# A change to a kernel

A Trainium2 kernel in raw Bass. Each change is traced through the code before it is run; then its result is given, and at the end why.

## The inputs

From the reference program:

~~~python
D_MODEL = 2048
BATCH = 1
SEQ = 256
DEPTH = 2
CHUNK = 64
Q_BLOCK = 128
N_A = DEPTH // 2
N_B = DEPTH - N_A
CONV_E = D_MODEL
CONV_WIDTH = 31
DIFF_HEADS = 8
DIFF_HEAD_DIM = 128
DIFF_QK = DIFF_HEADS * 2 * DIFF_HEAD_DIM
DIFF_V = DIFF_HEADS * 2 * DIFF_HEAD_DIM
EPS = 1e-6
DEPTH_2 = 1
SB_HEADS = 8
SB_HEAD_DIM = 128
SB_WIDTH = SB_HEADS * SB_HEAD_DIM
MLA_HEADS = 8
MLA_NOPE_DIM = 128
MLA_ROPE_DIM = 64
MLA_QK_DIM = MLA_NOPE_DIM + MLA_ROPE_DIM
MLA_V_DIM = 128
MLA_WIDTH = MLA_HEADS * MLA_V_DIM
Q_LORA_RANK = 512
KV_LORA_RANK = 256
ROPE_THETA = 10000.0
D_MIX = SB_WIDTH + MLA_WIDTH
IN_SPLITS = (SB_WIDTH, SB_WIDTH, SB_WIDTH, SB_WIDTH,
             Q_LORA_RANK, KV_LORA_RANK, MLA_ROPE_DIM, MLA_WIDTH)
D_IN = sum(IN_SPLITS)
_drawn_inputs = setup_inputs
def setup_inputs(seed=0):
    out = dict(first_inputs(seed))
    for name, value in second_inputs(seed + 1).items():
        if name != "x":
            out[name + "_2"] = value
    return out
def setup_inputs(seed=0):
    import zlib
    import numpy as np
    out = dict(_drawn_inputs(seed))
    spreads = {}
    factors = {'a_norm_g': 3.519,
     'a_ln_g': 4.238,
     'a_ln_b': 4.827,
     'kv_norm_g': 4.303,
     'k_norm_g': 5.376,
     'b_norm_g': 4.44,
     'b_q_norm_g': 5.962,
     'b_lambda': 4.225,
     'b_subln_g': 21.717,
     'q_norm_w_2': 30.462,
     'kv_norm_w_2': 19.667,
     'pre_norm_w_2': 2.962,
     'post_norm_w_2': 49.4}
    for name, (base, spread) in spreads.items():
        noise = np.random.default_rng([zlib.crc32(name.encode()), seed]).standard_normal(out[name].shape)
        drawn = base * np.exp(spread * noise) if base else spread * noise
        out[name] = __import__('jax').numpy.asarray(drawn.astype(out[name].dtype))
    for name, factor in factors.items():
        out[name] = (out[name] * factor).astype(out[name].dtype)
    return out
~~~

## The kernel

This version passes the check below. Parts that the changes do not touch are left out, as marked.

~~~python
import math
import numpy as np
import concourse.bass as bass
from concourse import mybir
from contextlib import ExitStack
F32 = mybir.dt.float32
F32R = mybir.dt.float32r
ACT = mybir.ActivationFunctionType
ALU = mybir.AluOpType
AX = mybir.AxisListType
P = 128
SEQ = 256
TT = SEQ // P
D = 2048
KT = D // P
NC = 512
# ... lines 17 to 19 left out
DH = 128
ROT = 64
HEADS = 8
LAM_INIT = 0.8 - 0.6 * math.exp(-0.3 * (2 - 1))
MASKED = -1e30
# ... lines 25 to 41 left out
C_Z, C_OUT, C_K, C_V, C_Q, C_ZB, C_OUTB = 8, 12, 16, 20, 24, 28, 32
C_CQ, C_CKV, C_QUP, C_KVUP, C_SBQ, C_SBK, C_SBV, C_MG, C_SG, C_OUT2 = 36, 37, 38, 42, 46, 48, 50, 52, 54, 56
NCH = len(CHUNKS)
UNITS = [(c, i) for c in range(NCH) for i in range(len(CHUNKS[c][3]) // 2)]
FIRST = [next(u for u, (c, _) in enumerate(UNITS) if c == n) for n in range(NCH)] + [len(UNITS)]
# ... lines 47 to 53 left out
for u in range(NU):
    if not WHOLE[u]:
        SPLIT_NO[u] = len(SPLITS)
# ... lines 57 to 62 stand in the diff
    T_EVENTS += [(f"k{j}", "copy"), (f"b{j + 1}", "lo")]
T_EVENTS += [("k3", "copy")] + [(f"q{j}", "copy") for j in range(4)] + [(f"og{j}", "mul0") for j in range(4)]
T_EVENTS += [(f"v{j}", "lo") for j in range(4)] + [("cq", "lo"), ("ckv", "lo")]
# ... lines 66 to 68 left out
T_EVENTS = [(n, "lo" if k == "mul0" else k) for n, k in T_EVENTS]
T_NO = {n: i for i, (n, _) in enumerate(T_EVENTS)}
# ... lines 71 to 78 stand in the diff
ROWS = {}
for name, n in (("a_norm_g", 16), ("a_ln_g", 16), ("a_ln_b", 16), ("a_dw_b", 16), ("kv_norm_g", 16),
# ... lines 81 to 103 left out
def hybrid_program(nc, t, out):
    with ExitStack() as ctx:
        def sb(name, shape, dt=F32):
            return ctx.enter_context(nc.sbuf_tensor(name, shape, dt))
        S = {n: ctx.enter_context(nc.semaphore(n)) for n in SEMS}
        x_res = sb("x_res", [P, TT, D])
        hi = {"A": sb("actA_hi", [P, KT, SEQ], F32R), "B": sb("actB_hi", [P, KT, SEQ], F32R)}
        lo = {"A": sb("actA_lo", [P, KT, SEQ], F32R), "B": sb("actB_lo", [P, KT, SEQ], F32R)}
# ... lines 112 to 114 left out
        stage = sb("stage", [P, 2, TT, NC])
        heads_out = sb("heads_out", [P, 4, TT, 2 * DH])
        work = sb("work", [P, 2, 384])
        probs_t = sb("probs_t", [P, 384])
        ident = sb("ident", [P, P])
        strict = sb("strict", [P, P])
# ... lines 121 to 127 stand in the diff
        pos_i = sb("pos_i", [P, TT], mybir.dt.int32)
        aux = sb("aux", [P, 14592])
        PS = ctx.enter_context(nc.psum_tensor("PS", [P, 8, NC], F32))
# ... lines 131 to 142 left out
        k_t = view(0, KT, SEQ)
        q_t = view(KT * SEQ, KT, SEQ)
        vals = view(2 * KT * SEQ, TT, D)
        H8 = HEADS * SEQ
        qn_t, kn_t, qr_t = view(0, HEADS, SEQ), view(H8, HEADS, SEQ), view(2 * H8, HEADS, SEQ)
        v_mla, sq_t, sk_t = view(3 * H8, TT, HEADS * DH), view(4 * H8, HEADS, SEQ), view(5 * H8, HEADS, SEQ)
        v_sb, kr_t = view(6 * H8, TT, HEADS * DH), view(7 * H8, SEQ)
# ... lines 150 to 155 left out
        def small(n):
            cursor[0] += n
            return st[:, cursor[0] - n:cursor[0]]
        root = {n: dict(ss=small(k), v=small(k), ln=small(k), y=small(k), t=small(k), r=small(k))
                for n, k in RS}
        k_scale = {f"{m}{j}": small(8) for m in "kq" for j in range(4)}
        cq_scale, ckv_scale = small(2), small(2)
        qk_gain, sub_gain = small(1), small(2)
        lam_sums, lam_exps, neg_lam = small(2), small(2), small(1)
# ... lines 165 to 171 stand in the diff
            return gains[:, r + i:r + i + 1]
        def act_hi(which, k):
            return hi[which][:, k, :]
        def chunk_bank(c, tok, w=None):
# ... lines 176 to 179 left out
            return PS[:, 4 + i, :].rearrange("p (c s) -> p c s", c=2)
        def chunk_done(eng, c):
# ... lines 182 to 189 stand in the diff
            for j in range(4):
# ... lines 191 to 193 left out
            for u, (c, i) in enumerate(UNITS):
# ... lines 195 to 204 left out
                if u == FIRST[C_SG]:
                    sp.wait_ge(S["m_out"], HEADS)
# ... lines 207 to 215 left out
        def _(pool):
            chain = nc.gpsimd
            chain.memset(ident[:, :], 0.0)
            chain.memset(strict[:, :], 1.0)
# ... lines 220 to 233 stand in the diff
                                base=0, pattern=[[1, P]], channel_multiplier=-1)
            chain.affine_select(out=after[:, :], in_=after[:, :], compare_op=ALU.is_gt, fill=0.0,
                                base=0, pattern=[[-1, P]], channel_multiplier=1).then_inc(S["consts_ready"], 1)
        @block.scalar
        def _(act):
            n_chain = [0]
            def link(ins):
# ... lines 241 to 246 stand in the diff
                act.dma_start(dst, src).then_inc(S["rows_loaded"], 16)
            for name, (r, n) in ROWS.items():
                src = t[name]
                src = src[0, :] if len(src.shape) == 2 else src
# ... lines 251 to 271 left out
            def hi_parts(name, which, k0, gain_name, n=4, g0=None):
                transposed(act, name)
                for i in range(n):
                    g = gain(gain_name, (k0 if g0 is None else g0) + i)
                    ins = nc.scalar.activation(act_hi(which, k0 + i), bank_pair(i // 2)[:, i % 2, :],
                                               ACT.Copy, scale=g)
# ... lines 278 to 283 stand in the diff
                    .then_inc(S["guess_ready"], 1)
            def squares_of_rows(name):
                for tok in range(TT):
                    ins = nc.scalar.activation(junk, x_res[:, tok, :], ACT.Square,
                                               accum_out=root[name]["ss"][:, tok:tok + 1])
                    if tok == 0:
                        link(ins)
                ins.then_inc(S["sumsq_ready"], 1)
            def squares_of_chunk(c, w, name, scale):
                for tok in range(TT):
                    ins = nc.scalar.activation(work[:, :, :].rearrange("p a b -> p (a b)")[:, 0:w],
                                               chunk_bank(c, tok, w), ACT.Square,
                                               scale=scale[:, tok:tok + 1],
                                               accum_out=root[name]["ss"][:, tok:tok + 1])
                    if tok == 0:
# ... lines 299 to 304 stand in the diff
                                               scale=scale[:, tok:tok + 1])
                if last:
                    ins.then_inc(S["chunk_read_act"], 1)
                return ins
# ... lines 309 to 313 left out
            def stage_at(i):
                return lambda tok: stage[:, i, tok, :]
            r_x, r_x1, r_x2 = root["x"]["r"], root["x1"]["r"], root["x2"]["r"]
# ... lines 317 to 328 left out
            guess("x")
            act.wait_ge(S["lam_in"], 1)
            nc.scalar.activation(lam_exps, lam_sums, ACT.Exp).then_inc(S["lam_exp"], 1)
            act.wait_ge(S["angle_ready"], 1)
# ... lines 333 to 338 stand in the diff
                    act.wait_ge(S["x_scale_ready"], 1)
                    if j:
                        act.wait_ge(S["y_ready"], j)
                    evacuate(c - 1, stage_at(0), ACT.Copy, r_x)
# ... lines 343 to 351 left out
                if u == 84:
                    guess("ln")
                if u == 85:
                    act.wait_ge(S["moments_full"], 1)
                    nc.scalar.activation(moments.rearrange("p a b -> p (a b)"), PS[:, 6, :], ACT.Copy)\
# ... lines 357 to 362 stand in the diff
                                                   scale=gain("a_ln_g", k), bias=gain("a_ln_b", k))
                    ins.then_inc(S["silu_ready"], 1)
                if u in (73, 80, 90, 96):
                    j = (73, 80, 90, 96).index(u)
# ... lines 367 to 390 left out
                for m, c0, dst, scale in (("k", C_K, k_t, 1.0), ("q", C_Q, q_t, qk_gain)):
                    if s == 0 and c0 < c <= c0 + 4:
# ... lines 393 to 404 left out
                        ins.then_inc(S["sumsq_ready"], 1)
                        guess(f"{m}{j}")
                    if s == 2 and c0 < c <= c0 + 4:
                        j = c - c0 - 1
                        copy_pairs(f"{m}{j}", lambda i: dst[:, 4 * j + 2 * i:4 * j + 2 * i + 2, :], scale)
# ... lines 410 to 448 stand in the diff
                                                   ACT.Copy, scale=sub_gain[:, i % 2:i % 2 + 1])
                        if i % 2:
                            ins.then_inc(S["t_hi_ready"], 1)
                if s == 1 and C_OUTB < c <= C_CQ:
# ... lines 453 to 485 left out
                if s == 0 and C_QUP < c <= C_KVUP:
# ... lines 487 to 492 left out
                    ins.then_inc(S["chunk_read_act"], 1)
# ... lines 494 to 500 left out
                if s == 0 and C_KVUP < c <= C_SBQ:
# ... lines 502 to 516 left out
                    ins.then_inc(S["chunk_read_act"], 1)
# ... lines 518 to 520 left out
                for m, c0, dst, scale in (("sq", C_SBQ, sq_t, float(DH ** -0.5)), ("sk", C_SBK, sk_t, 1.0)):
                    if s == 0 and c0 < c <= c0 + 2:
                        j = c - c0 - 1
                        transposed(act, f"ku{j + 2}" if m == "sq" else f"sq{j}")
                        evacuate(c - 1, stage_at(j), ACT.Copy, r_x2)
                    if s == 2 and c0 < c <= c0 + 2:
                        j = c - c0 - 1
                        copy_pairs(f"{m}{j}", lambda i: dst[:, 4 * j + 2 * i:4 * j + 2 * i + 2, :], scale)
# ... lines 529 to 540 stand in the diff
                    if b == 2:
                        act.wait_ge(S["m_pt"], h + 1)
                        nc.scalar.activation(probs_t[:, :], PS[:, 7, 0:384], ACT.Copy)\
                            .then_inc(S["m_pt_copied"], 1)
                    if b == 3:
                        act.wait_ge(S["m_out"], h + 1)
                        nc.scalar.activation(qn_t[:, h, :], PS[:, 6, 0:SEQ], ACT.Copy)\
                            .then_inc(S["m_out_copied"], 1)
                for m, c0, k0 in (("mg", C_MG, 8), ("sg", C_SG, 0)):
                    if s == 0 and c0 < c <= c0 + 2:
# ... lines 551 to 556 stand in the diff
                        for i in range(2):
                            act.wait_ge(S["t_multiplied"], MUL_NO[f"{m}{j}"] * 2 + i + 1)
# ... lines 559 to 565 stand in the diff
                        link(nc.scalar.activation(work[:, 0, :], PS[:, 6, 0:384], ACT.Abs))
                        link(nc.scalar.activation(work[:, 0, :], work[:, 0, :], ACT.Exp, scale=-1.0))
                        nc.scalar.activation(work[:, 0, :], work[:, 0, :], ACT.Ln, bias=1.0)\
                            .then_inc(S["s_soft"], 1)
                    if b == 2:
                        act.wait_ge(S["s_logit"], h + 1)
                        nc.scalar.activation(work[:, 0, :], probs_t[:, :], ACT.Exp).then_inc(S["s_weight"], 1)
# ... lines 573 to 576 left out
                if s == 0 and c > C_OUT2:
                    j = c - C_OUT2 - 1
                    chunk_done(act, c - 1)
                    for tok in range(TT):
                        ins = nc.scalar.activation(work[:, :, :].rearrange("p a b -> p (a b)")[:, 0:NC],
                                                   chunk_bank(c - 1, tok), ACT.Square,
                                                   accum_out=y_sums[:, 4 * tok + j:4 * tok + j + 1])
# ... lines 584 to 588 left out
            for tok in range(TT):
                ins = nc.scalar.activation(work[:, :, :].rearrange("p a b -> p (a b)")[:, 0:NC],
                                           chunk_bank(NCH - 1, tok), ACT.Square,
                                           accum_out=y_sums[:, 4 * tok + 3:4 * tok + 4])
# ... lines 593 to 597 left out
        def _(dve):
            n_chain = [0]
            V = nc.vector
            def note(ins):
                n_chain[0] += 1
                ins.then_inc(S["dve_chain"], 1)
                return n_chain[0]
            def link(ins):
                dve.wait_ge(S["dve_chain"], note(ins))
# ... lines 607 to 618 left out
            def lo_parts(which, k0, g, n=4, whole=False):
                for i in range(n):
                    if i % 2 == 0:
                        hi_bank()
                    ins = V.scalar_tensor_tensor(lo[which][:, k0 + i, :], bank_pair(i // 2)[:, i % 2, :], g(i),
                                                 hi[which][:, k0 + i, :].bitcast(F32), ALU.mult, ALU.subtract)
                    if whole:
                        ins = V.tensor_scalar(x_t[:, k0 + i, :], bank_pair(i // 2)[:, i % 2, :], g(i), None,
                                              ALU.mult)
                ins.then_inc(S["lo_ready"], 1)
# ... lines 629 to 640 left out
            def variance(name, scale, wait=True):
                if wait:
                    dve.wait_ge(S["sumsq_ready"], SS_NO[name] + 1)
                V.tensor_scalar(root[name]["v"], root[name]["ss"], scale, EPS, ALU.mult, ALU.add)\
                    .then_inc(S["var_ready"], 1)
            def refine(name):
                r = root[name]
                dve.wait_ge(S["guess_ready"], RS_NO[name] + 1)
                link(V.tensor_tensor(r["t"], r["y"], r["y"], ALU.mult))
                link(V.tensor_tensor(r["t"], r["t"], r["v"], ALU.mult))
                link(V.tensor_scalar(r["t"], r["t"], -0.5, 1.5, ALU.mult, ALU.add))
                return V.tensor_tensor(r["r"], r["y"], r["t"], ALU.mult)
# ... lines 653 to 665 left out
            V.tensor_reduce(lam_sums, lam_prod, AX.X, ALU.add).then_inc(S["lam_in"], 1)
# ... lines 667 to 670 left out
            dve.wait_ge(S["dve_chain"], n)
# ... lines 672 to 691 left out
            refine("x").then_inc(S["x_scale_ready"], 1)
# ... lines 693 to 696 left out
            link(V.tensor_tensor(rope[:, 3, :, :], rope[:, 3, :, :], rope[:, 3, :, :], ALU.mult))
            link(V.tensor_scalar(rope[:, 3, :, :], rope[:, 3, :, :], -2.0, 1.0, ALU.mult, ALU.add))
            sin_t, cos_t = rope[:, 2, :, :], rope[:, 3, :, :]
            r_x1, r_x2 = root["x1"]["r"], root["x2"]["r"]
            tap_list = [(k + i, tap) for k in range(0, KT, 2) for tap in range(TAPS) for i in range(2)]
            tap_at = [0]
            tap_done = {}
            def convolve(j, n):
                end = min(tap_at[0] + n, (j + 1) * 4 * TAPS)
                for k, tap in tap_list[tap_at[0]:end]:
                    src = y_pad[:, k, tap:tap + SEQ]
                    if tap == 0:
                        ins = V.tensor_scalar(conv[:, k, :], src, taps[:, k, 0:1], gain("a_dw_b", k),
                                              ALU.mult, ALU.add)
                    else:
                        dve.wait_ge(S["dve_chain"], tap_done[k])
# ... lines 713 to 719 left out
            def scale_heads(c, j, m):
                name = f"{m}{j}"
                dve.wait_ge(S["sumsq_ready"], SS_NO[name] + 1)
                for tok in range(TT):
                    n = note(V.tensor_reduce(root[name]["ss"][:, 4 * tok:4 * tok + 4],
                                             stage[:, j % 2, tok, :].rearrange("p (h d) -> p h d", h=4),
                                             AX.X, ALU.add))
                dve.wait_ge(S["dve_chain"], n)
                variance(name, 1.0 / DH, wait=False)
# ... lines 729 to 733 left out
                dve.wait_ge(S["dve_chain"], n)
                for tok in range(TT):
                    sc = k_scale[name][:, 4 * tok:4 * tok + 4].unsqueeze(2).to_broadcast([P, 4, DH])
# ... lines 737 to 749 stand in the diff
                co = cos_t.unsqueeze(2).to_broadcast(shape)
                si = sin_t.unsqueeze(2).to_broadcast(shape)
# ... lines 752 to 758 left out
            for u, (c, s) in enumerate(UNITS):
# ... lines 760 to 775 left out
                if u == 84:
# ... lines 777 to 779 left out
                    dve.wait_ge(S["dve_chain"], n)
                    V.tensor_scalar(root["ln"]["v"], mv[:, 1:4:2], 1.0, EPS, ALU.mult, ALU.add)\
# ... lines 782 to 804 left out
                if u == FIRST[C_K] + 2:
                    variance("x1", 1.0 / D)
                    refine("x1").then_inc(S["x1_scale_ready"], 1)
                if s == 4 and C_K <= c < C_V:
                    lo_parts("B", 4 * (c - C_K), gain_of("b_norm_g", 4 * (c - C_K)))
                if s == 0 and C_K < c <= C_V:
                    if c == C_K + 1:
                        dve.wait_ge(S["x1_scale_ready"], 1)
# ... lines 813 to 829 stand in the diff
                        for tok, (f, e) in enumerate(((0, 128), (128, 384))):
                            n = note(V.tensor_scalar(work[:, 1, f:e], work[:, 1, f:e], neg_r[:, tok:tok + 1],
                                                     None, ALU.mult))
                        dve.wait_ge(S["dve_chain"], n)
                        for tok, (f, e) in enumerate(((0, 128), (128, 384))):
                            ins = V.scalar_tensor_tensor(work[:, 0, f:e], work[:, 0, f:e],
# ... lines 836 to 860 stand in the diff
                    lo_parts("B", 4 * (c - C_OUTB - 1), gain_of("pre_norm_w_2", 4 * (c - C_OUTB - 1)))
                if u == FIRST[C_CQ] + 2:
                    variance("x2", 1.0 / D)
                    refine("x2").then_inc(S["x2_scale_ready"], 1)
                if u == FIRST[C_CKV]:
                    variance("cq", 1.0 / 512)
                    link(refine("cq"))
                    V.tensor_tensor(cq_scale, root["cq"]["r"], r_x2, ALU.mult).then_inc(S["cq_scale"], 1)
                if u == FIRST[C_CKV] + 2:
                    lo_parts("A", 0, gain_of("q_norm_w_2", 0))
                if u == FIRST[C_QUP]:
                    variance("ckv", 1.0 / 256)
                    link(refine("ckv"))
                    V.tensor_tensor(ckv_scale, root["ckv"]["r"], r_x2, ALU.mult).then_inc(S["ckv_scale"], 1)
# ... lines 875 to 880 left out
                if s == 0 and C_QUP < c <= C_KVUP:
                    j = c - C_QUP - 1
                    dve.wait_ge(S["chunk_read_act"], acts_up_to(c - 1))
                    tmp = [rope[:, i, :, :] for i in (4, 5, 0, 1)]
                    for h in range(2):
                        a = qu_stage[:, j % 2, :, h * 192 + DH:h * 192 + DH + ROT].unsqueeze(2)
                        ins = rotate(a, 1, (tmp[2 * h].unsqueeze(2), tmp[2 * h + 1].unsqueeze(2)))
# ... lines 888 to 902 stand in the diff
                        dve.wait_ge(S["m_exp"], h + 1)
                        link(V.reciprocal(recips[:, 0:2], sums[:, 0:2]))
                        for tok, (f, e) in enumerate(((0, 128), (128, 384))):
# ... lines 906 to 908 left out
                for m, c0, k0 in (("mg", C_MG, 8), ("sg", C_SG, 0)):
                    if s == 2 and c0 < c <= c0 + 2:
                        j = c - c0 - 1
# ... lines 912 to 918 stand in the diff
                        a = a.rearrange("p (b n) -> p b n", n=P)[:, 0:3:2, :]
                        return V.tensor_tensor(a, a, strict[:, :].unsqueeze(1).to_broadcast([P, 2, P]), ALU.mult)
                    if b == 1:
# ... lines 922 to 924 left out
                        mask_strict(work[:, 1, :]).then_inc(S["s_keep"], 1)
                    if b == 2:
# ... lines 927 to 930 left out
                        mask_strict(work[:, 0, :]).then_inc(S["s_masked"], 1)
# ... lines 932 to 935 left out
            link(V.tensor_reduce(root["post"]["ss"], y_sums.rearrange("p (t j) -> p t j", t=TT), AX.X, ALU.add))
            variance("post", 1.0 / D, wait=False)
# ... lines 938 to 941 left out
                    V.scalar_tensor_tensor(a, a, root["post"]["r"][:, tok:tok + 1],
                                           x_res[:, tok, j * NC:(j + 1) * NC], ALU.mult, ALU.add)\
                        .then_inc(S["final_ready"], 1)
        @block.tensor
        def _(pe):
            T = nc.tensor
# ... lines 948 to 958 left out
            def transpose_chunk(name, src, n=4):
                t_free(name)
                for i in range(n):
                    for tok in range(TT):
# ... lines 963 to 968 stand in the diff
                return lambda tok, i: x_res[:, tok, j * NC + i * P:j * NC + (i + 1) * P]
# ... lines 970 to 991 left out
            def products(u):
                c, i = UNITS[u]
                _, _, w, kts, which, k_first = CHUNKS[c]
                if i == 0 and c >= 2:
# ... lines 996 to 998 left out
                    else:
                        pe.wait_ge(S["chunk_read_act" if c - 2 not in B_CHUNKS else "y_ready"],
                                   acts_up_to(c - 2) if c - 2 not in B_CHUNKS else (c - 1) // 2)
                pe.wait_ge(S["lo_ready"], LO_NO[source[c, kts[2 * i + 1]]] + 1)
                first, last = i == 0, i == len(kts) // 2 - 1
# ... lines 1004 to 1011 left out
                else:
# ... lines 1013 to 1015 left out
                    for kk in range(2):
                        k = k_first + kts[2 * i + kk]
                        for tok in range(TT):
                            ah = hi[which][:, k, tok * P:(tok + 1) * P]
                            al = lo[which][:, k, tok * P:(tok + 1) * P]
                            bank = chunk_bank(c, tok)
# ... lines 1022 to 1035 left out
            for u, (c, s) in enumerate(UNITS):
# ... lines 1037 to 1061 left out
                if u in (89, 91, 93, 97):
                    j = (89, 91, 93, 97).index(u)
                    pe.wait_ge(S["chunk_read_act"], acts_up_to(C_Z + j))
# ... lines 1065 to 1069 left out
                for m, c0 in (("k", C_K), ("q", C_Q)):
                    if s == 2 and c0 < c <= c0 + 4:
                        j = c - c0 - 1
                        pe.wait_ge(S["chunk_read_dve"], j + 1 + (4 if m == "q" else 0))
# ... lines 1074 to 1105 stand in the diff
                if s == 1 and C_OUTB < c <= C_CQ:
                    j = c - C_OUTB - 1
                    pe.wait_ge(S["x2_ready"], j + 1)
                    transpose_chunk(f"v{j}", rows(j))
                if u == FIRST[C_CKV] + 2:
                    pe.wait_ge(S["chunk_read_act"], acts_up_to(C_CQ))
                    transpose_chunk("cq", staged(0))
                if u == FIRST[C_QUP] + 2:
                    pe.wait_ge(S["chunk_read_act"], acts_up_to(C_CKV))
# ... lines 1115 to 1124 left out
                for j in range(4):
# ... lines 1126 to 1137 left out
                    if u == FIRST[C_KVUP + j + 1] + 1:
                        pe.wait_ge(S["chunk_read_act"], acts_up_to(C_KVUP + j))
                        transpose_chunk(f"ku{j}", staged(j % 2), n=2)
                for m, c0 in (("sq", C_SBQ), ("sk", C_SBK), ("mg", C_MG), ("sg", C_SG)):
                    if s == 2 and c0 < c <= c0 + 2:
# ... lines 1143 to 1149 stand in the diff
                            pe.wait_ge(S["m_out_copied"], h)
                        else:
                            pe.wait_ge(S["t_copied"], COPY_NO["ku3"] + 1)
# ... lines 1153 to 1161 stand in the diff
                            ins = T.transpose(PS[:, 7, i * P:(i + 1) * P], work[:, h % 2, i * P:(i + 1) * P],
                                              ident[:, :])
                        ins.then_inc(S["m_pt"], 1)
                    if b == 3:
                        pe.wait_ge(S["m_pt_copied"], h + 1)
                        T.matmul(PS[:, 6, 0:SEQ], v_mla[:, 0, h * DH:(h + 1) * DH], probs_t[:, 0:SEQ],
# ... lines 1168 to 1174 stand in the diff
                            pe.wait_ge(S["s_out_copied"], h)
                        else:
                            pe.wait_ge(S["m_out_copied"], HEADS)
# ... lines 1178 to 1186 left out
                    if b == 3:
                        pe.wait_ge(S["s_masked"], h + 1)
                        pe.wait_ge(S["chunk_read_act"], acts_up_to(C_SBV + 1))
# ... lines 1190 to 1195 left out
def acts_up_to(c):
    return sum(1 for n in range(c + 1) if n not in BY_DVE and n not in B_CHUNKS)
# ... lines 1198 to 1209 left out
    for tok in range(TT):
        ins = nc.vector.tensor_tensor(yw[:, tok, j * NC:(j + 1) * NC], chunk_bank(c, tok),
                                      post_gain[:, j * NC:(j + 1) * NC], ALU.mult)
# ... lines 1213 to 1235 left out
~~~

## The check

Each version is built for the chip and then run in the instruction-level simulator with its race detector on. The run must end, and the outputs must be finite and agree with the reference within bounds. A version can fail by a data race, a semaphore race, a deadlock, NaN or inf, wrong values, a read of memory that it has not written, or a refusal by the build. The simulator fills memory that was never written with NaN and refuses most reads of bytes that still belong to an earlier tile.

## Change 1, to the kernel above

~~~diff
--- before.py
+++ after.py
@@ -57,6 +57,11 @@
         SPLITS.append(u)
 RAW, PARTS = 4, 3
 AHEAD = PARTS - 1
+DIFF_FROM, DIFF_STEP = FIRST[C_ZB] - 8, 5
+MLA_FROM, MLA_STEP = FIRST[C_SBQ] + 3, 5
+SB_FROM, SB_STEP = FIRST[C_MG], 4
+GATE_AT = [FIRST[C_ZB + 1], FIRST[C_ZB + 2], FIRST[C_ZB + 3], FIRST[C_OUTB] + 2]
+OG_AT = [GATE_AT[0] + 2, GATE_AT[1] + 2, GATE_AT[2] + 2, GATE_AT[3] + 1]
 T_EVENTS = [(f"x{j}", "lo") for j in range(4)] + [(f"y{j}", "copy") for j in range(4)]
 T_EVENTS += [(f"z{j}", "mul") for j in range(4)] + [(f"w{j}", "lo") for j in range(4)] + [("b0", "lo")]
 for j in range(3):
@@ -71,8 +76,8 @@
 LO_NO = {n: i for i, n in enumerate([n for n, k in T_EVENTS if k != "copy"])}
 MUL_NO = {n: i for i, n in enumerate([n for n, k in T_EVENTS if k == "mul"])}
 COPY_NO = {n: i for i, n in enumerate([n for n, k in T_EVENTS if k == "copy"])}
-RS = [("x", 2), ("ln", 2), ("x1", 2)] + [(f"k{j}", 8) for j in range(4)] + [(f"q{j}", 8) for j in range(4)]
-RS += [(f"o{h}", 2) for h in range(HEADS)] + [("x2", 2), ("cq", 2), ("ckv", 2), ("post", 2)]
+RS = [("x", 2), ("ln", 2), ("x1", 2)] + [(f"k{j}", 8) for j in range(4)] + [(f"q{j}", 8) for j in range(3)]
+RS += [("o0", 2), ("q3", 8)] + [(f"o{h}", 2) for h in range(1, HEADS)] + [("x2", 2), ("cq", 2), ("ckv", 2), ("post", 2)]
 RS_NO = {n: i for i, (n, _) in enumerate(RS)}
 SS_NO = {n: i for i, n in enumerate([n for n, _ in RS if n != "ln"])}
 BY_DVE = set(range(C_OUT, C_V)) | set(range(C_Q, C_ZB)) | set(range(C_OUTB, C_CQ)) | set(range(C_OUT2, NCH))
@@ -121,7 +126,7 @@
         after = sb("after", [P, P])
         ones = sb("ones", [P, P])
         neg_ones = sb("neg_ones", [P, P])
-        half_mask = sb("half_mask", [P, 64])
+        mask_row = sb("mask_row", [1, P + 64])
         gains = sb("gains", [P, NROWS + 6])
         st = sb("st", [P, 1024])
         rope = sb("rope", [P, 8, TT, 32])
@@ -165,7 +170,7 @@
         bn = small(2 * 4 * 6)
         mv = small(4)
         y_sums = small(8)
-        max_, neg_max, sums, recips, neg_r = small(4), small(4), small(4), small(4), small(2)
+        neg_max, sums, recips, neg_r = small(4), small(4), small(4), small(2)
         pos_f = small(2)
         def gain(name, i):
             r, _ = ROWS[name]
@@ -182,8 +187,6 @@
             eng.wait_ge(S["units_done"], FIRST[c + 1])
         def transposed(eng, name):
             eng.wait_ge(S["t_full"], T_NO[name] + 1)
-        def blocks(a):
-            return a.rearrange("p (b n) -> p b n", n=64)[:, 1:6:4, :]
         block = ctx.enter_context(nc.Block())
         @block.sync
         def _(sp):
@@ -220,14 +223,15 @@
             chain.memset(after[:, :], -1.0)
             chain.memset(ones[:, :], 1.0)
             chain.memset(neg_ones[:, :], -1.0)
-            chain.memset(half_mask[:, :], 0.0)
+            chain.memset(mask_row[:, 64:P], 0.0)
+            chain.memset(mask_row[:, 0:64], 1.0)
+            chain.memset(mask_row[:, P:P + 64], MASKED)
             chain.memset(y_pad[:, :, 0:PAD], 0.0)
             inv_freq = np.float32(ROPE_THETA) ** (-np.arange(0, ROT, 2, dtype=np.float32) / np.float32(ROT))
             for i in range(ROT // 2):
                 last = chain.memset(rope[:, 7, 0, i:i + 1], float(inv_freq[i]))
             last.then_inc(S["consts_ready"], 1)
             pool.wait_ge(S["consts_ready"], 1)
-            chain.memset(half_mask[0:64, :], MASKED)
             chain.affine_select(out=ident[:, :], in_=ident[:, :], compare_op=ALU.not_equal, fill=1.0,
                                 base=0, pattern=[[-1, P]], channel_multiplier=1)
             chain.affine_select(out=strict[:, :], in_=strict[:, :], compare_op=ALU.is_gt, fill=0.0,
@@ -241,6 +245,12 @@
                 n_chain[0] += 1
                 ins.then_inc(S["act_chain"], 1)
                 act.wait_ge(S["act_chain"], n_chain[0])
+            EXP_LN, SILU, SIGMOID = "natural_log_exp_and_others", "silu_and_others", "sigmoid_and_others"
+            table = [None]
+            def want(name):
+                if table[0] != name:
+                    nc.scalar.preload_act_table_set(name)
+                    table[0] = name
             n_rows = [0]
             def load_rows(dst, src):
                 n_rows[0] += 16
@@ -278,6 +288,7 @@
                     if i % 2:
                         ins.then_inc(S["t_hi_ready"], 1)
             def guess(name):
+                want(EXP_LN)
                 act.wait_ge(S["var_ready"], RS_NO[name] + 1)
                 link(nc.scalar.activation(root[name]["ln"], root[name]["v"], ACT.Ln))
                 nc.scalar.activation(root[name]["y"], root[name]["ln"], ACT.Exp, scale=-0.5)\
@@ -299,6 +310,8 @@
                         link(ins)
                 ins.then_inc(S["sumsq_ready"], 1)
             def evacuate(c, dst, func, scale, w=None, last=True):
+                if func != ACT.Copy:
+                    want(SILU if func == ACT.Silu else SIGMOID)
                 chunk_done(act, c)
                 for tok in range(TT):
                     ins = nc.scalar.activation(dst(tok), chunk_bank(c, tok, w), func,
@@ -333,6 +346,7 @@
             nc.scalar.activation(rope[:, 2, :, :], rope[:, 0, :, :], ACT.Sin)
             nc.scalar.activation(rope[:, 3, :, :], rope[:, 0, :, :], ACT.Sin, scale=0.5)\
                 .then_inc(S["sines_ready"], 1)
+            table[0] = "sines"
             for u, (c, s) in enumerate(UNITS):
                 if s == 0 and 1 <= c <= C_Z and c % 2:
                     j = c // 2
@@ -357,6 +371,7 @@
                         .then_inc(S["moments_ready"], 1)
                 if 86 <= u < 90:
                     j = u - 86
+                    want(SILU)
                     act.wait_ge(S["normed"], j + 1)
                     for k in range(4 * j, 4 * j + 4):
                         ins = nc.scalar.activation(conv[:, k, :], conv[:, k, :], ACT.Silu,
@@ -410,39 +425,40 @@
                 if s == 0 and C_V < c <= C_V + 4:
                     j = c - C_V - 1
                     evacuate(c - 1, lambda tok: vals[:, tok, j * NC:(j + 1) * NC], ACT.Copy, r_x1)
-                if C_ZB <= c < C_OUTB:
-                    h, b = 2 * (c - C_ZB) + s // 4, s % 4
-                    if b == 0:
+                h, b = divmod(u - DIFF_FROM, DIFF_STEP)
+                if 0 <= h < HEADS:
+                    if b == 1:
+                        want(EXP_LN)
                         act.wait_ge(S["d_negmax"], h + 1)
                         for m in range(2):
                             for tok, (f, e) in enumerate(((0, 128), (128, 384))):
                                 i = 2 * m + tok
-                                ins = nc.scalar.activation(work[:, m, f:e], work[:, m, f:e], ACT.Exp,
+                                ins = nc.scalar.activation(work[:, m, f:e], PS[:, 6 + m, f:e], ACT.Exp,
                                                            bias=neg_max[:, i:i + 1],
                                                            accum_out=sums[:, i:i + 1])
                         ins.then_inc(S["d_exp"], 1)
-                    if b == 2:
+                    if b == 3:
                         act.wait_ge(S["d_pt"], h + 1)
                         nc.scalar.activation(probs_t[:, :], PS[:, 6, 0:384], ACT.Copy)\
                             .then_inc(S["d_pt_copied"], 1)
-                    if b == 3:
-                        act.wait_ge(S["d_out"], h + 1)
-                        for tok in range(TT):
-                            ins = nc.scalar.activation(work[:, tok, 0:2 * DH],
-                                                       PS[:, 7, tok * 256:(tok + 1) * 256], ACT.Square,
-                                                       accum_out=root[f"o{h}"]["ss"][:, tok:tok + 1])
-                        ins.then_inc(S["sumsq_ready"], 1)
-                        guess(f"o{h}")
+                h, b = divmod(u - DIFF_FROM - DIFF_STEP, DIFF_STEP)
+                if 0 <= h < HEADS and b == 0:
+                    act.wait_ge(S["on_ready"], h + 1)
+                    for tok in range(TT):
+                        ins = nc.scalar.activation(work[:, tok, 0:2 * DH], heads_out[:, h % 4, tok, :],
+                                                   ACT.Square, accum_out=root[f"o{h}"]["ss"][:, tok:tok + 1])
+                    ins.then_inc(S["sumsq_ready"], 1)
+                    guess(f"o{h}")
                 if s == 0 and C_ZB < c <= C_OUTB:
                     j = c - C_ZB - 1
                     if j < 2:
                         transposed(act, f"q{j + 2}")
                     else:
                         act.wait_ge(S["d_gated"], j - 1)
-                    evacuate(c - 1, stage_at(j % 2), ACT.Silu, r_x1, last=False)\
-                        .then_inc(S["chunk_read_act"], 1)
-                if s == 2 and C_ZB < c <= C_OUTB:
-                    j = c - C_ZB - 1
+                    evacuate(c - 1, stage_at(j % 2), ACT.Silu, r_x1)
+                    want(EXP_LN)
+                if u in OG_AT:
+                    j = OG_AT.index(u)
                     transposed(act, f"og{j}")
                     for i in range(4):
                         ins = nc.scalar.activation(act_hi("A", 4 * j + i), bank_pair(i // 2)[:, i % 2, :],
@@ -529,12 +545,12 @@
                 if s == 0 and C_SBV < c <= C_SBV + 2:
                     j = c - C_SBV - 1
                     evacuate(c - 1, lambda tok: v_sb[:, tok, j * NC:(j + 1) * NC], ACT.Copy, r_x2)
-                h, b = divmod(u - FIRST[C_SBQ] - 3, 5)
+                h, b = divmod(u - MLA_FROM, MLA_STEP)
                 if 0 <= h < HEADS:
                     if b == 0:
                         act.wait_ge(S["m_negmax"], h + 1)
                         for tok, (f, e) in enumerate(((0, 128), (128, 384))):
-                            ins = nc.scalar.activation(work[:, h % 2, f:e], work[:, h % 2, f:e], ACT.Exp,
+                            ins = nc.scalar.activation(work[:, h % 2, f:e], PS[:, 6, f:e], ACT.Exp,
                                                        bias=neg_max[:, tok:tok + 1],
                                                        accum_out=sums[:, tok:tok + 1])
                         ins.then_inc(S["m_exp"], 1)
@@ -551,6 +567,7 @@
                         j = c - c0 - 1
                         transposed(act, f"sk{j}" if m == "mg" else f"mg{j}")
                         evacuate(c - 1, stage_at(j), ACT.Silu, r_x2)
+                        want(EXP_LN)
                     if s == 2 and c0 < c <= c0 + 2:
                         j = c - c0 - 1
                         gated = qn_t if m == "mg" else sq_t
@@ -559,7 +576,7 @@
                             nc.scalar.activation(hi["A"][:, k0 + 4 * j + 2 * i:k0 + 4 * j + 2 * i + 2, :],
                                                  gated[:, 4 * j + 2 * i:4 * j + 2 * i + 2, :], ACT.Copy)\
                                 .then_inc(S["t_hi_ready"], 1)
-                h, b = divmod(u - FIRST[C_MG], 4)
+                h, b = divmod(u - SB_FROM, SB_STEP)
                 if 0 <= h < HEADS:
                     if b == 0:
                         act.wait_ge(S["s_scores"], h + 1)
@@ -737,13 +754,6 @@
                     ins = V.tensor_tensor(stage[:, j % 2, tok, :].rearrange("p (h d) -> p h d", h=4),
                                           chunk_bank(c, tok).rearrange("p (h d) -> p h d", h=4), sc, ALU.mult)
                 ins.then_inc(S["chunk_read_dve"], 1)
-            def masked_scores(m, bank):
-                src = PS[:, bank, 0:384].rearrange("p (b n) -> p b n", n=64)
-                dst = work[:, m, :].rearrange("p (b n) -> p b n", n=64)
-                note(V.tensor_copy(dst[:, 0:1, :], src[:, 0:1, :]))
-                note(V.tensor_copy(dst[:, 2:5, :], src[:, 2:5, :]))
-                mask = half_mask[:, :].unsqueeze(1).to_broadcast([P, 2, 64])
-                return note(V.tensor_tensor(dst[:, 1:6:4, :], src[:, 1:6:4, :], mask, ALU.add))
             def rotate(a, heads, tmp):
                 x1, x2 = a[:, :, :, 0:32], a[:, :, :, 32:64]
                 shape = [P, TT, heads, 32]
@@ -813,17 +823,14 @@
                     scale_heads(c - 1, c - C_K - 1, "k")
                 if s == 0 and C_Q < c <= C_ZB:
                     scale_heads(c - 1, c - C_Q - 1, "q")
-                if C_ZB <= c < C_OUTB:
-                    h, b = 2 * (c - C_ZB) + s // 4, s % 4
+                h, b = divmod(u - DIFF_FROM, DIFF_STEP)
+                if 0 <= h < HEADS:
                     if b == 0:
                         dve.wait_ge(S["d_scores"], h + 1)
-                        masked_scores(0, 6)
-                        n = masked_scores(1, 7)
-                        dve.wait_ge(S["dve_chain"], n)
-                        note(V.reduce_max(max_[:, 0:4:2], work[:, :, 0:128], AX.X))
-                        link(V.reduce_max(max_[:, 1:4:2], work[:, :, 128:384], AX.X))
-                        V.tensor_scalar(neg_max, max_, -1.0, None, ALU.mult).then_inc(S["d_negmax"], 1)
-                    if b == 1:
+                        V.reduce_max(neg_max[:, 0:4:2], PS[:, 6:8, 0:128], AX.X, negate=True)
+                        V.reduce_max(neg_max[:, 1:4:2], PS[:, 6:8, 128:384], AX.X, negate=True)\
+                            .then_inc(S["d_negmax"], 1)
+                    if b == 2:
                         dve.wait_ge(S["d_exp"], h + 1)
                         link(V.reciprocal(recips, sums))
                         link(V.tensor_scalar(neg_r, recips[:, 2:4], neg_lam, None, ALU.mult))
@@ -836,25 +843,28 @@
                                                          recips[:, tok:tok + 1], work[:, 1, f:e],
                                                          ALU.mult, ALU.add)
                         ins.then_inc(S["d_probs"], 1)
-                    if b == 3:
-                        variance(f"o{h}", 1.0 / (2 * DH))
-                        link(refine(f"o{h}"))
+                    if b == 4:
+                        dve.wait_ge(S["d_out"], h + 1)
+                        V.tensor_copy(heads_out[:, h % 4, :, :],
+                                      PS[:, 7, :].rearrange("p (t n) -> p t n", t=TT))\
+                            .then_inc(S["on_ready"], 1)
+                h, b = divmod(u - DIFF_FROM - DIFF_STEP, DIFF_STEP)
+                if 0 <= h < HEADS and b == 0:
+                    variance(f"o{h}", 1.0 / (2 * DH))
+                if 0 <= h < HEADS and b == 1:
+                    note(refine(f"o{h}"))
+                if u in GATE_AT:
+                    j = GATE_AT.index(u)
+                    dve.wait_ge(S["chunk_read_act"], acts_up_to(C_ZB + j))
+                    for h in (2 * j, 2 * j + 1):
                         for tok in range(TT):
-                            ins = V.tensor_scalar(heads_out[:, h % 4, tok, :],
-                                                  PS[:, 7, tok * 256:(tok + 1) * 256],
-                                                  root[f"o{h}"]["r"][:, tok:tok + 1], None, ALU.mult)
-                        ins.then_inc(S["on_ready"], 1)
-                if s == 0 and C_ZB < c <= C_OUTB:
-                    j = c - C_ZB - 1
-                    dve.wait_ge(S["on_ready"], 2 * j + 2)
-                    dve.wait_ge(S["chunk_read_act"], acts_up_to(c - 1))
-                    for i in range(2):
-                        a = heads_out[:, (2 * j + i) % 4, :, :]
-                        ins = V.tensor_tensor(a, a, stage[:, j % 2, :, 256 * i:256 * i + 256], ALU.mult)
+                            a = heads_out[:, h % 4, tok, :]
+                            ins = V.scalar_tensor_tensor(
+                                a, a, root[f"o{h}"]["r"][:, tok:tok + 1],
+                                stage[:, j % 2, tok, 256 * (h % 2):256 * (h % 2) + 256], ALU.mult, ALU.mult)
                     ins.then_inc(S["d_gated"], 1)
-                if s == 2 and C_ZB < c <= C_OUTB:
-                    j = c - C_ZB - 1
-                    lo_parts("A", 4 * j, lambda i: sub_gain[:, i % 2:i % 2 + 1])
+                if u in OG_AT:
+                    lo_parts("A", 4 * OG_AT.index(u), lambda i: sub_gain[:, i % 2:i % 2 + 1])
                 if s == 0 and C_OUTB < c <= C_CQ:
                     add_residual(c - 1, "x2_ready")
                 if s == 1 and C_OUTB < c <= C_CQ:
@@ -888,15 +898,12 @@
                         if h == 0:
                             note(ins)
                     ins.then_inc(S["qu_roped"], 1)
-                h, b = divmod(u - FIRST[C_SBQ] - 3, 5)
+                h, b = divmod(u - MLA_FROM, MLA_STEP)
                 if 0 <= h < HEADS:
                     if b == 0:
-                        m = h % 2
                         dve.wait_ge(S["m_scores"], h + 1)
-                        dve.wait_ge(S["dve_chain"], masked_scores(m, 6))
-                        note(V.reduce_max(max_[:, 0:1], work[:, m, 0:128], AX.X))
-                        link(V.reduce_max(max_[:, 1:2], work[:, m, 128:384], AX.X))
-                        V.tensor_scalar(neg_max[:, 0:2], max_[:, 0:2], -1.0, None, ALU.mult)\
+                        V.reduce_max(neg_max[:, 0:1], PS[:, 6, 0:128], AX.X, negate=True)
+                        V.reduce_max(neg_max[:, 1:2], PS[:, 6, 128:384], AX.X, negate=True)\
                             .then_inc(S["m_negmax"], 1)
                     if b == 1:
                         m = h % 2
@@ -912,7 +919,7 @@
                         src, done = (qn_t, "m_out_copied") if m == "mg" else (sq_t, "s_out_copied")
                         gated_parts(f"{m}{j}", src, 4 * j, "A", k0 + 4 * j,
                                     lambda: dve.wait_ge(S[done], 4 * j + 4))
-                h, b = divmod(u - FIRST[C_MG], 4)
+                h, b = divmod(u - SB_FROM, SB_STEP)
                 if 0 <= h < HEADS:
                     z = PS[:, 6, 0:384]
                     def mask_strict(a):
@@ -963,6 +970,9 @@
                         at = (i % 2) * SEQ + tok * P
                         ins = T.transpose(PS[:, 4 + i // 2, at:at + P], src(tok, i), ident[:, :])
                 ins.then_inc(S["t_full"], 1)
+            def mask_late_keys(bank, end):
+                return T.matmul(PS[:, bank, end - 64:end], mask_row[0:1, 0:P], mask_row[0:1, P:P + 64],
+                                start=False, stop=True)
             def staged(buf):
                 return lambda tok, i: stage[:, buf, tok, i * P:(i + 1) * P]
             def rows(j):
@@ -1074,32 +1084,34 @@
                         transpose_chunk(f"{m}{j}", staged(j % 2))
                 if s == 4 and C_K <= c < C_V:
                     transpose_chunk(f"b{c - C_K}", rows(c - C_K))
-                if C_ZB <= c < C_OUTB:
-                    h, b = 2 * (c - C_ZB) + s // 4, s % 4
+                h, b = divmod(u - DIFF_FROM, DIFF_STEP)
+                if 0 <= h < HEADS:
                     if b == 0:
                         pe.wait_ge(S["t_copied"], COPY_NO[f"q{h // 2}"] + 1)
                         if h:
                             pe.wait_ge(S["on_ready"], h)
                         for m in range(2):
                             q, k = q_t[:, 2 * h + m, :], k_t[:, 2 * h + m, :]
-                            T.matmul(PS[:, 6 + m, 0:P], q[:, 0:P], k[:, 0:P], start=True, stop=True)
-                            ins = T.matmul(PS[:, 6 + m, P:384], q[:, P:SEQ], k[:, :], start=True, stop=True)
+                            T.matmul(PS[:, 6 + m, 0:P], q[:, 0:P], k[:, 0:P], start=True, stop=False)
+                            mask_late_keys(6 + m, P)
+                            T.matmul(PS[:, 6 + m, P:384], q[:, P:SEQ], k[:, :], start=True, stop=False)
+                            ins = mask_late_keys(6 + m, 384)
                         ins.then_inc(S["d_scores"], 1)
-                    if b == 2:
+                    if b == 3:
                         pe.wait_ge(S["d_probs"], h + 1)
                         for i in range(3):
                             ins = T.transpose(PS[:, 6, i * P:(i + 1) * P], work[:, 0, i * P:(i + 1) * P],
                                               ident[:, :])
                         ins.then_inc(S["d_pt"], 1)
-                    if b == 3:
+                    if b == 4:
                         pe.wait_ge(S["d_pt_copied"], h + 1)
                         v0, v1 = (vals[:, i, 256 * h:256 * h + 256] for i in range(2))
                         T.matmul(PS[:, 7, 0:256], probs_t[:, 0:P], v0, start=True, stop=True)
                         T.matmul(PS[:, 7, 256:512], probs_t[:, P:2 * P], v0, start=True, stop=False)
                         T.matmul(PS[:, 7, 256:512], probs_t[:, 2 * P:3 * P], v1, start=False, stop=True)\
                             .then_inc(S["d_out"], 1)
-                if s == 2 and C_ZB < c <= C_OUTB:
-                    j = c - C_ZB - 1
+                if u in OG_AT:
+                    j = OG_AT.index(u)
                     pe.wait_ge(S["d_gated"], j + 1)
                     transpose_chunk(f"og{j}", lambda tok, i: heads_out[:, (2 * j + i // 2) % 4, tok,
                                                                        (i % 2) * P:(i % 2 + 1) * P])
@@ -1143,7 +1155,7 @@
                         j = c - c0 - 1
                         pe.wait_ge(S["chunk_read_act"], acts_up_to(c - 1))
                         transpose_chunk(f"{m}{j}", staged(j))
-                h, b = divmod(u - FIRST[C_SBQ] - 3, 5)
+                h, b = divmod(u - MLA_FROM, MLA_STEP)
                 if 0 <= h < HEADS:
                     if b == 0:
                         if h:
@@ -1153,9 +1165,9 @@
                         for (o, e), (qf, qe), (kf, ke) in (((0, P), (0, P), (0, P)),
                                                            ((P, 384), (P, SEQ), (0, SEQ))):
                             T.matmul(PS[:, 6, o:e], qn_t[:, h, qf:qe], kn_t[:, h, kf:ke], start=True, stop=False)
-                            ins = T.matmul(PS[:, 6, o:e], qr_t[0:ROT, h, qf:qe], kr_t[0:ROT, kf:ke],
-                                           start=False, stop=True)
-                        ins.then_inc(S["m_scores"], 1)
+                            T.matmul(PS[:, 6, o:e], qr_t[0:ROT, h, qf:qe], kr_t[0:ROT, kf:ke],
+                                     start=False, stop=False)
+                            ins = mask_late_keys(6, e).then_inc(S["m_scores"], 1)
                     if b == 2:
                         pe.wait_ge(S["m_probs"], h + 1)
                         for i in range(3):
@@ -1168,7 +1180,7 @@
                                  start=True, stop=False)
                         T.matmul(PS[:, 6, P:SEQ], v_mla[:, 1, h * DH:(h + 1) * DH], probs_t[:, SEQ:384],
                                  start=False, stop=True).then_inc(S["m_out"], 1)
-                h, b = divmod(u - FIRST[C_MG], 4)
+                h, b = divmod(u - SB_FROM, SB_STEP)
                 if 0 <= h < HEADS:
                     if b == 0:
                         if h:
~~~

### Trace

1. Hunks in order.
 - Constants: DIFF/MLA/SB_FROM and STEP, GATE_AT, OG_AT. SB_STEP is 4 and MLA_STEP is 5, as before.
 - RS: `o0` now stands before `q3`, which renumbers `var_ready`, `guess_ready` and `sumsq_ready`.
 - `half_mask` becomes `mask_row` [1, 192]; `max_` and `blocks` go.
 - Pool: three memsets of `mask_row`.
 - ACT: `want` table preloads in guess, evacuate, silu and exp.
 - ACT diff attention: Exp from PS banks 6 and 7; squares from `heads_out`; og at OG_AT.
 - ACT MLA: Exp from PS bank 6.
 - DVE: `masked_scores` removed; negated maxima straight from PSUM; `heads_out` copied out of bank 7; gate fused with the norm.
 - PE: `mask_late_keys`, diff schedule, MLA scores and the increment of `m_scores`.

2. RS order. Take D = DIFF_FROM = FIRST[C_ZB] - 8, with full chunks of 8 units (KT 16, two k tiles per unit). Do the numbered waits still follow issue order? Head 0 occupies D to D+4, and its squares and `guess("o0")` come at D+5. `scale_heads` for q3 runs at `s == 0 and C_Q < c <= C_ZB` with c = 28, which is D+8. Head 1's squares come at D+10. The order is o0, q3, o1, as the new RS states; q2 at D comes before. It closes.

3. `mask_row`. Who writes it? Columns 0:64 get 1.0, 64:128 get 0.0, 128:192 get MASKED, all before `last.then_inc(S["consts_ready"], 1)`. PE's initial wait is in lines left out; PE also needs `ident`, made by the same engine later. The matmul has K = 1, M = 128, N = 64. For query rows 0 to 63 it adds -1e30, for rows 64 to 127 it adds 0. The columns are `end - 64:end`: 64:128 and 320:384, the late half of each diagonal block. These are the columns that the removed `1:6:4` blocks of 64 addressed. Values agree.

4. PSUM accumulation. Does the second `start=True` in a bank damage the first group? The Trainium skill's PSUM page says that such a matmul clears written bits over the whole bank, not data. The group on 0:128 has received its mask before the `start=True` on 128:384 is issued, and matmuls complete in program order. No partial sum is open at that point, so nothing is lost.

5. Diff scores for head 0. PE increments `d_scores` once, after both m loops. DVE waits for 1, reads `PS[:, 6:8, 0:128]` and `128:384` and increments `d_negmax`. ACT waits, reads banks 6 and 7 and increments `d_exp`. DVE forms the probabilities and increments `d_probs`; PE then transposes into bank 6. Bank 7 is written at b == 4 after `d_pt_copied`, which follows `d_exp`. DVE copies bank 7 and increments `on_ready`; PE of the next head waits on `on_ready` >= h. Is `work` free for the squares of head h at D+5(h+1)? ACT writes work and then Exp of the next head, with the `link` in `guess` waiting between them, while PE's transposes of work preceded `d_pt`, which ACT awaited. Ordered.

6. The gate and its `r` operand. `note(refine(f"o{h}"))` increments `dve_chain` but does not wait. Does a wait stand before the gate reads `root["o.."]["r"]`?
 - GATE_AT[0] = FIRST[29] = D+16 reads o0 and o1. The refine of o1 is at D+11, and head 2 at D+12 runs `link(V.reciprocal(recips, sums))`, whose wait covers every earlier note. Covered.
 - GATE_AT[1] = D+24: the refine of o3 is at D+21, and head 4's link at D+22 covers it.
 - GATE_AT[2] = D+32: the refine of o5 is at D+31, and head 6's b == 2 unit is D+32 itself; that block stands before the gate in the loop body. Covered.
 - GATE_AT[3] = FIRST[C_OUTB] + 2 = D+42 reads o6 and o7. The refine of o7 is at 5*7+5+1 = D+41. No head 8 exists, so no link comes at D+42. The gate's only printed wait is `chunk_read_act` for C_ZB + 3, met by an ACT evacuation at D+40 that does not depend on this refine.

7. Could something else order that o7 read? `add_residual` needs c > C_OUTB, `lo_parts` for og3 is at D+43, and the four printed gate instructions carry no chain wait. The h = 6 instructions come between, but no semaphore does. The Trainium skill's VectorE page says that the DRAIN after every DVE op does not make a same-engine read-after-write safe, and names per-partition scalar operands as read stale when adjacent. The intervening ops soften the silicon hazard, but the accesses remain unordered by any printed wait. This is a possible data race; omitted lines at the head of the DVE loop could matter.

8. MLA scores. The old code had `ins.then_inc(S["m_scores"], 1)` after the loop over two column blocks. The new line is `ins = mask_late_keys(6, e).then_inc(S["m_scores"], 1)`, at the indentation of the matmuls, so it runs inside that loop. Per head `m_scores` now rises by 2: head 0 gives 1 after columns 0:128 and 2 after 128:384. Head 1 gives 3 and 4; head 7 ends at 16.

9. The consumer still has `dve.wait_ge(S["m_scores"], h + 1)`. Head 0 waits for 1, which the first block meets. DVE then reads `PS[:, 6, 0:128]` while PE writes `PS[:, 6, 128:384]`, the same bank and the same quadrants, and next reads `PS[:, 6, 128:384]` itself. Does any other wait hold DVE until the second block is done? DVE's b == 0 block has only that wait before its two reductions. So the read and the write are unordered. For head 1 the wait is for 2, already met by head 0's second increment, so DVE may read bank 6 before head 1's scores exist; head 7 waits for 8, met by head 3. ACT's Exp relies on `m_negmax`, which carries the same early release.

10. Other readings of that fault. The increments all come from one engine in order, so no two engines compete to meet the wait; it is satisfied too early by a known increment. No wait goes unmet, so a hang does not follow from it. `preload_act_table_set` cannot be judged from the printed lines.

11. Weighing. The surest fault is step 9: the doubled increment leaves DVE's reads of bank 6 unordered with PE's writes from the first MLA head on, on every schedule. Step 7's unordered read of o7's scale comes earlier and is of the same kind. Wrong values would come only after such a race is reported. The forecast is a data race with a PSUM bank conflict.

Verdict before the run: it fails with a data race (chance of passing: 3 in 100).

### Result

The version failed with a data race.

~~~text
RaceCondition: Single-core race (core 0)
READ(st) without proper synchronization with prior op WRITE(st) which is DVE instruction #1070, but this READ is only synchronized with DVE instructions through #1069.
Prior Instruction I-4928 : DVE TensorTensor wait:S[dve_chain]>=651 out=[dt.float32@st_set+514:[[1024, 128], [1, 2]]] in=[dt.float32@st_set+510:[[1024, 128], [1, 2]], dt.float32@st_set+512:[[1024, 128], [1, 2]]] op=AluOpType.mult  update:S[dve_chain]++1
Current Instruction I-4934 : DVE TensorScalarPtr out=[dt.float32@heads_out_set+1536:[[2048, 128], [1, 256]]] in=[dt.float32@heads_out_set+1536:[[2048, 128], [1, 256]], dt.float32@st_set+514:[[1024, 128], [1, 1]], dt.float32@stage_set+1280:[[2048, 128], [1, 256]]] op0=AluOpType.mult reverse0=False op1=AluOpType.mult reverse1=False apply_transpose=False is_tensor_scalar_addr=False is_scalar_tensor_tensor=True is_tensor_tensor_scan=False negate_second_output=False 
~~~

## Trying a fix

Step 7 found it: I-4928 is o7's `refine`, writing st 514 as DVE #1070; I-4934 is the gate at `GATE_AT[3]`, reading 514 though synchronized only through #1069. `note` must become a wait. Steps 8 and 9's doubled `m_scores`, hidden behind it, needs one increment per head.

~~~diff
--- before.py
+++ after.py
@@ -853,5 +853,5 @@
                     variance(f"o{h}", 1.0 / (2 * DH))
                 if 0 <= h < HEADS and b == 1:
-                    note(refine(f"o{h}"))
+                    link(refine(f"o{h}"))
                 if u in GATE_AT:
                     j = GATE_AT.index(u)
@@ -1168,5 +1168,6 @@
                             T.matmul(PS[:, 6, o:e], qr_t[0:ROT, h, qf:qe], kr_t[0:ROT, kf:ke],
                                      start=False, stop=False)
-                            ins = mask_late_keys(6, e).then_inc(S["m_scores"], 1)
+                            ins = mask_late_keys(6, e)
+                        ins.then_inc(S["m_scores"], 1)
                     if b == 2:
                         pe.wait_ge(S["m_probs"], h + 1)
~~~

`link` makes DVE wait for each head's scale before the following gate; the increment it waits for was already there, so no count changes and no hang follows. `m_scores` again ends at 8, matching `h + 1`, and comes after both masked blocks. The main remaining risk is a fault in the later MLA or table-set code, which the first run had not reached; the printed waits there close. Chance of passing: 87 in 100.

The patched version passed the check.

The pass confirms that the o7 read is ordered now. It does not prove the `m_scores` hunk, which no run tested alone, and the patched version was not run on a chip. `link` cures the fault at its source, but also waits after heads 0 to 6, whose reads later links already cover; it gives up that deferral. A wait before the four gate instructions would be another place.

## Why change 1 failed

The rule comes from the message: a DVE read must be synchronized with the earlier DVE write of the same bytes; queue order is not enough. Before the change `link(refine(f"o{h}"))` stood directly before the reads and waited.

On a chip the harm is unclear: the VectorE page says the DRAIN after every DVE op does not protect a read-after-write, but measured one intervening op as removing the stale read, and two gate instructions of head 6 intervene here.

The trace in hindsight. The forecast of a data race was right, but step 11 ranked another cause first, and its "with a PSUM bank conflict" is false: the reported accesses are to `st`, in SBUF. Steps 6 and 7 hold the reported cause.

Step 7's "This is a possible data race" is hedged, not false: the printed waits leave the read unordered, and only lines left out could have ordered it. The result settles that nothing there does. Step 11 itself says that step 7's read comes earlier, yet its forecast follows the later fault.

Step 9's arithmetic recounts: `m_scores` rises by 2 per head against `h + 1`. The failing run stopped before that fault, so no run reported it.

To carry over. When a linked same-engine write becomes a bare increment, check every reader for a wait that covers it, above all the last iteration, where the next iteration's wait no longer exists.
